# A change to a kernel

A Trainium2 kernel in Tile. Each change is traced through the code before it is run; then its result is given, and at the end why.

## The inputs

From the reference program:

~~~python
D_MODEL = 1024
BATCH = 1
SEQ = 512
DEPTH = 1
CONV_DIM = 512
CONV_WIDTH = 3
N_HEADS = 16
N_KV_HEADS = 4
HEAD_DIM = 64
GROUP = N_HEADS // N_KV_HEADS
CMP_LEN = 32
CMP_STRIDE = 16
CMP_HIDDEN = 256
SEL_LEN = 64
SEL_TOP = 16
WINDOW = 512
Q_BLOCK = 64
N_NSA_BRANCHES = 3
D_FF = -(-8 * D_MODEL // (3 * 256)) * 256
EPS = 1e-6
Q_COLS = N_HEADS * HEAD_DIM
KV_COLS = N_KV_HEADS * HEAD_DIM
IN_SIZES = (CONV_DIM, CONV_DIM, CONV_DIM, Q_COLS,
            KV_COLS, KV_COLS, KV_COLS, KV_COLS, KV_COLS, KV_COLS,
            N_NSA_BRANCHES * N_HEADS, D_MODEL, D_MODEL)
IN_COLS = sum(IN_SIZES)
N_MEM = 256
MLA_HEADS = 4
QK_NOPE = 128
QK_ROPE = 64
QK_HEAD = QK_NOPE + QK_ROPE
V_HEAD = 128
Q_LORA = 384
KV_LORA = 256
ROPE_THETA = 10000.0
Q_BLOCK_2 = 128
HG_HEADS = 4
HG_DK = 128
HG_DV = 128
HG_CHUNK = 64
MEM_HEADS = 4
MEM_HEAD_DIM = 128
MLA_WIDTH = MLA_HEADS * V_HEAD
HG_KWIDTH = HG_HEADS * HG_DK
HG_WIDTH = HG_HEADS * HG_DV
MEM_WIDTH = MEM_HEADS * MEM_HEAD_DIM
def setup_inputs(seed=0):
    out = dict(first_inputs(seed))
    for name, value in second_inputs(seed + 1).items():
        if name != "x":
            out[name + "_2"] = value
    return out
def setup_inputs(seed=0):
    import zlib
    import numpy as np
    out = dict(_drawn_inputs(seed))
    spreads = {}
    factors = {'cmp_pos_k': 8.0,
     'q_a_norm_2': 2.721,
     'mla_q_norm_2': 2.776,
     'mla_k_norm_2': 2.769,
     'hg_lb_logits_2': 8.0,
     'hg_out_norm_2': 3.986,
     'mem_q_norm_2': 3.381,
     'mla_out_norm_2': 3.414,
     'mem_out_norm_2': 3.598,
     'norm_ffn_2': 4.468}
    for name, (base, spread) in spreads.items():
        noise = np.random.default_rng([zlib.crc32(name.encode()), seed]).standard_normal(out[name].shape)
        drawn = base * np.exp(spread * noise) if base else spread * noise
        out[name] = __import__('jax').numpy.asarray(drawn.astype(out[name].dtype))
    for name, factor in factors.items():
        out[name] = (out[name] * factor).astype(out[name].dtype)
    return out
~~~

## The kernel

This version passes the check below. Parts that the changes do not touch are left out, as marked.

~~~python
import itertools
import math
from contextlib import ExitStack
import numpy as np
import concourse.bass as bass
import concourse.tile as tile
from concourse import mybir
F32 = mybir.dt.float32
F32R = mybir.dt.float32r
U8 = mybir.dt.uint8
I32 = mybir.dt.int32
AF = mybir.ActivationFunctionType
ALU = mybir.AluOpType
AX = mybir.AxisListType
PSUM = bass.MemoryType.PSUM
P = 128
S = 512
NT = S // P
D = 1024
KD = D // P
FF = 2816
NF = FF // P
EARLY = 3
FILL = [1, 0, 0, 0, 0, 0, 0, 1, 0, 0, 0, 1, 2, 2, 2, 2]
PLAIN = ((0, "g"), (0, "u"), (1, "g"), (1, "u"), (2, "g"), (3, "g"))
EPS = 1e-6
NEG = -1e30
GUARD = 1e29
LEVELS = (1, 2, 4, 8, 16, 32, 64)
MASKED = LEVELS[:5]
SHIFT = 1.5 * 2.0**23
def cut12(x):
    out = []
    for _ in range(3):
        e = 2.0 ** (math.floor(math.log2(x)) - 11)
        out.append(math.floor(x / e) * e)
        x -= out[-1]
    return out + [x]
class Stream:
    def __init__(self):
        self.unit, self.at, self.size = {}, {}, 0
    def add(self, name, a):
        self.unit[name] = a.reshape(P, -1)
    def lin(self, name, w, kts=None):
        k = w.shape[0] // P
        t = w.reshape(k, P, w.shape[1]).transpose(1, 0, 2)
        self.add(name, t if kts is None else t[:, kts])
    def quarters(self, name, w):
        k = w.shape[0] // P
        t = w.reshape(2, k // 2, P, 2, P).transpose(2, 3, 0, 1, 4)
        self.add(name, np.stack([t[:, i, j] for i, j in ((0, 1), (0, 0), (1, 0), (1, 1))], 1))
    def place(self, name):
        n = self.unit[name].shape[1]
        self.at[name] = self.size
        self.size += P * n
        return self.at[name], n
    def total(self):
        return sum(a.size for a in self.unit.values())
    def array(self):
        assert len(self.at) == len(self.unit)
        return np.concatenate([np.ascontiguousarray(self.unit[n]).reshape(-1) for n in self.at])
class Consts:
    def __init__(self):
        self.parts, self.at, self.n = [], {}, 0
    def add(self, name, a):
        a = np.ascontiguousarray(a, np.float32)
        self.at[name] = (self.n, a.shape[1])
        self.parts.append(a)
        self.n += a.shape[1]
    def vec(self, name, v):
        self.add(name, v.reshape(-1, P).T)
    def array(self):
        return np.ascontiguousarray(np.concatenate(self.parts, 1))
def layout(i):
    ws, cs = Stream(), Consts()
    w_in = i["w_in"][0]
    cut = np.cumsum([0, 512, 512, 512, 1024, 256, 256, 256, 256, 256, 256, 48, 1024, 1024])
    (wb, wc, wh, wq, wkc, wvc, wks, wvs, wkw, wvw, wgb, wgc, wga) = [
        w_in[:, cut[j] : cut[j + 1]] for j in range(13)
    ]
    for br, wv in ((0, wvs), (1, wvw)):
        w = np.concatenate([wv, wgb[:, 24 * br : 24 * br + 24]], 1)
        for half in range(2):
            ws.lin(f"v{br}{half}", w, slice(4 * half, 4 * half + 4))
    for k in range(KD):
        ws.add(f"first{k}", np.concatenate([wkc, wvc[:, :P]], 1)[k * P : k * P + P])
# ... lines 87 to 98 left out
    for t in range(4):
        for n, w in (("cc", wc), ("ch", wh), ("cb", wb)):
            ws.lin(f"{n}{t}", w[:, t * P : t * P + P])
    wco, wao, wo = i["w_conv_out"][0], i["w_attn_out"][0], i["w_o"][0]
    for t in range(8):
        c = slice(t * P, t * P + P)
        ws.lin(f"co{t}", wco[:, c])
        ws.lin(f"ao{t}", wao[:, c])
    for t in range(0, 8, 2):
        c = slice(t * P, t * P + 2 * P)
        ws.quarters(f"gc{t}", wgc[:, c])
        ws.quarters(f"ga{t}", wga[:, c])
    for t in range(8):
        ws.lin(f"wo{t}", wo[:, t * P : t * P + P])
    def ffn(n, wg, wu, wd):
        for t, m in ((t, m) for t in range(NF) for m in "gu"):
            w = wg if m == "g" else wu
            if (t, m) in PLAIN:
                ws.lin(f"{n}{m}{t}", w[:, t * P : t * P + P])
            elif t % 2 == 0:
                ws.quarters(f"{n}{m}{t}", w[:, t * P : t * P + 2 * P])
        for t in range(8):
            for h, k in enumerate((slice(0, 8), slice(8, 16), slice(16, 22))):
                ws.lin(f"{n}d{t}{h}", wd[:, t * P : t * P + P], k)
    ffn("f1", i["w_gate"][0], i["w_up"][0], i["w_down"][0])
# ... lines 124 to 130 left out
    for half in range(2):
        w = np.concatenate([whi[:, 256 * half : 256 * half + 256], wkr[:, 32 * half : 32 * half + 32]], 1)
        for m in range(2):
            ws.lin(f"hi{half}{m}", w, slice(4 * m, 4 * m + 4))
    for n, w in (("cq", wcq), ("ckv", wckv), ("hg", whg), ("mq", wmq)):
        for t in range(w.shape[1] // P):
            ws.lin(f"{n}{t}", w[:, t * P : t * P + P])
    wmem = j["w_mem_kv"][0]
    for t in range(4):
        ws.lin(f"mk{t}", wmem[:, t * P : t * P + P])
    for half in range(2):
        for m in range(2):
            ws.lin(f"mv{half}{m}", wmem[:, 512 + 256 * half : 768 + 256 * half], slice(4 * m, 4 * m + 4))
    for half in range(2):
        ws.lin(f"uq{half}", j["w_uq"][0][:, 384 * half : 384 * half + 384])
    wukv = j["w_ukv"][0].reshape(256, 4, 2, 128)
    for m in range(2):
        ws.lin(f"ukv{m}", wukv[:, :, m].reshape(256, 512))
    wout = j["w_out"][0]
    for n, r in (("oa", 0), ("or", 512), ("om", 1024)):
        for t in range(0, KD, 2):
            ws.lin(f"{n}{t}", wout[r : r + 512, t * P : t * P + 2 * P])
    ffn("f2", j["w_gate"][0], j["w_up"][0], j["w_down"][0])
    for n in ("norm_mix", "norm_ffn", "norm_mem", "q_a_norm", "kv_a_norm", "hg_out_norm", "mem_q_norm",
              "mem_k_norm", "mla_out_norm", "mem_out_norm"):
        cs.vec(n, j[n][0])
    cs.vec("lb0", j["hg_lb_logits"][0])
    cs.vec("lb1", j["hg_lb_logits"][1])
    for n in ("mla_q_norm", "mla_k_norm"):
        cs.vec(n, j[n][0][:128])
        cs.add(n + "_pe", np.broadcast_to(j[n][0][128:], (P, 64)))
    inv = 10000.0 ** (-np.arange(32) / 32.0)
    cs.add("inv_freq", np.broadcast_to(inv, (P, 32)))
    cs.vec("g_mix", i["g_mix"][0])
    cs.vec("g_ffn", i["g_ffn"][0])
    cs.vec("g_final", i["g_final"])
    cs.vec("conv_w", i["conv_w"][0])
    for c in "kv":
        p = i["cmp_pos_" + c][0].reshape(2, 16, 64).transpose(0, 2, 1).reshape(P, 16)
        cs.add("pos_" + c, p)
    cs.add("ident", np.eye(P))
    t = np.arange(P)
    cs.add("causal", np.concatenate([np.zeros((P, 384)), np.where(t[None] <= t[:, None], 0, NEG)], 1))
    tt, n = np.arange(S).reshape(NT, P).T, np.arange(32)
    cs.add("cmpneg", np.where(n * 16 + 31 <= tt[:, :, None], 0, -NEG).reshape(P, NT * 32))
    def tiles(a):
        return a.T.reshape(-1, P, a.shape[0])
    arrays = {
        "cs": cs.array(),
        "masks": np.concatenate(
            [(t // m % 2 == 0)[:, None] & (t[None] // m == t[:, None] // m + 1) for m in MASKED], 1
        ).astype(np.float32),
        "pos": np.ascontiguousarray(j["positions"].reshape(NT, P).T),
        "mt": np.ascontiguousarray(tiles(j["mem"][0])),
        "xt": np.ascontiguousarray(tiles(i["x"][0])),
    }
    return arrays, ws, cs.at
class Ring:
    def __init__(self, k, n):
        self.k, self.at = k, 0
        self.slots = [k.free2.pop(0) for _ in range(n)]
    def new(self, n, shape=(P, S), dt=F32):
        self.at += 1
        tag = self.slots[self.at % len(self.slots)]
        return self.k.sp.tile(list(shape), dt, tag=tag, name=self.k.name(n))
    def close(self):
        self.k.free2 += self.slots
class Kernel:
    def __init__(self, ctx, tc, d, ws, cat):
        self.tc, self.nc, self.d, self.ws = tc, tc.nc, d, ws
        self.n = 0
        self.wl_engine = tc.nc.vector
        self.side = ("T", 2)
        self.banks = 0
        e = ctx.enter_context
        self.cp = e(tc.tile_pool(name="const", bufs=1))
        self.wp = e(tc.tile_pool(name="weights", bufs=1))
        self.sp = e(tc.tile_pool(name="slots", bufs=1))
        self.pp = e(tc.tile_pool(name="psum", bufs=1, space=PSUM))
        self.free2 = [f"s{j}" for j in range(33)]
        self.free8 = [f"b{j}" for j in range(12)]
        self.tags = {}
        nc = self.nc
        ncs = d["cs"].shape[1]
        self.cst = self.cp.tile([P, ncs], F32, name="cst")
        self.cat = cat
        self.c = {k: self.cst[:, a : a + n] for k, (a, n) in cat.items()}
        self.ident = self.c["ident"]
        self.zero = self.cp.tile([P, 1], F32, name="zero")
        nc.gpsimd.memset(self.zero, 0.0)
        self.halfpi = self.cp.tile([P, 1], F32, name="halfpi")
        nc.vector.memset(self.halfpi, math.pi / 2)
        self.ones = self.cp.tile([P, 1], F32, name="ones")
        nc.vector.memset(self.ones, 1.0)
    def pair_masks(self):
        nc = self.nc
        self.masks = self.cp.tile([P, len(MASKED) * P], U8, name="masks")
        for j in range(2):
            w = len(MASKED) * P // 2
            t = self.new("masks")
            nc.scalar.dma_start(t[:, :w], self.d["masks"][:, j * w : j * w + w])
            nc.gpsimd.tensor_copy(self.masks[:, j * w : j * w + w], t[:, :w])
            self.free(t)
    def name(self, n):
        self.n += 1
        return f"{n}_{self.n}"
    def new(self, n, shape=(P, S), dt=F32, big=False):
        tag = (self.free8 if big else self.free2).pop(0)
        n = self.name(n)
        t = self.sp.tile(list(shape), dt, tag=tag, name=n)
        self.tags[id(t)] = (tag, big, t)
        return t
    def free(self, *ts):
        for t in ts:
            tag, big, _ = self.tags.pop(id(t))
            (self.free8 if big else self.free2).append(tag)
    def ring(self, n):
        return Ring(self, n)
    def misc(self, n, shape=(P, S), dt=F32):
        return self.rm.new(n, shape, dt)
    def new8(self, n, dt=F32):
        return self.new(n, (P, 4, S), dt, True)
    def ps(self, tag, bufs, shape=(P, S)):
        return self.pp.tile(list(shape), F32, tag=tag, bufs=bufs, name=self.name(tag))
    def small(self, n, w, bufs=1, dt=F32):
        n1 = self.name(n)
        return self.cp.tile([P, w], dt, tag=n1 if bufs == 1 else f"{n}{w}", bufs=bufs, name=n1)
    def load(self, name, *dims):
        nc = self.nc
        off, n = self.ws.place(name)
        raw = self.wp.tile([P, n], F32, tag="raw", bufs=2, name=self.name("raw"))
        nc.sync.dma_start(raw, self.d["ws"][off : off + P * n].rearrange("(p n) -> p n", p=P))
        wh = self.wp.tile([P, n], F32R, tag="wh", bufs=3, name=self.name("wh"))
        wl = self.wp.tile([P, n], F32R, tag="wl", bufs=3, name=self.name("wl"))
        nc.scalar.copy(wh, raw)
        if self.wl_engine is nc.gpsimd:
            nc.scalar.activation(wl, wh.bitcast(F32), AF.Copy, scale=-1.0)
            nc.gpsimd.dma_start(wl, raw, accum_op=ALU.add)
        else:
            nc.vector.tensor_sub(wl, raw, wh.bitcast(F32))
        k = n // dims[-1]
        return tuple(w.rearrange("p (k c) -> p k c", k=k) for w in (wh, wl))
    def mm3(self, out, a, b, first=True, last=True):
        mm = self.nc.tensor.matmul
        mm(out, a[0], b[0], start=first, stop=False)
        mm(out, a[0], b[1], start=False, stop=False)
        mm(out, a[1], b[0], start=False, stop=last)
    def lin(self, w, x, out=None, first=True, last=True, k0=0):
        if out is None:
            out = self.ps("mm", 3)
        k = w[0].shape[1]
        for j in range(k):
            self.mm3(out, (w[0][:, j], w[1][:, j]), x[k0 + j], first and j == 0, last and j == k - 1)
        return out
    def split(self, h, l, src):
        self.nc.scalar.copy(h, src)
        self.nc.vector.tensor_sub(l, src, h.bitcast(F32))
    def split_gain(self, h, l, src, g):
        self.nc.scalar.activation(h, src, AF.Copy, scale=g)
        self.nc.vector.scalar_tensor_tensor(l, src, g, h.bitcast(F32), op0=ALU.mult, op1=ALU.subtract)
    def parts(self, raw):
        q, n = raw.shape[1:]
        w = [self.wp.tile([P, q * n], F32R, tag=t, bufs=3, name=self.name(t)) for t in ("wh", "wl")]
        w = [a.rearrange("p (q n) -> p q n", q=q) for a in w]
        self.split(*w, raw)
        return [[a[:, j].rearrange("p (k c) -> p k c", c=P) for a in w] for j in range(q)]
    def product(self, out, w, x, part, first=True, last=True):
        for k, (h, l) in enumerate(x):
            self.mm3(
                out, [a[:, k] for a in w], (h[:, part], l[:, part]), first and k == 0, last and k == len(x) - 1
            )
    def halves(self, src, rb, gain, out, done=None):
        nc = self.nc
        W = S // 2
        rest = []
        for k in range(4):
            x1, x2, t12, t34 = (self.new("xs") for _ in range(4))
            for x, j in ((x1, k), (x2, k + 4)):
                a = src(j)
                nc.vector.scalar_tensor_tensor(x, a, gain[:, j : j + 1], rb, op0=ALU.mult, op1=ALU.mult)
                if done is not None:
                    done(a)
            h, l = (self.new("xp", (P, 7, W), F32R, True) for _ in range(2))
            out.append((h, l))
            self.split(h[:, 0], l[:, 0], x1[:, :W])
            self.split(h[:, 1:3], l[:, 1:3], x2.rearrange("p (a b) -> p a b", a=2))
            nc.gpsimd.tensor_sub(t12[:, :W], x1[:, W:], x1[:, :W])
# ... lines 318 to 328 left out
    def quarters(self, name):
        nc = self.nc
        off, n = self.ws.place(name)
        raw = self.new("raw", (P, 4, S), big=True)
        nc.sync.dma_start(raw, self.d["ws"][off : off + P * n].rearrange("(p n) -> p n", p=P))
        c, d = (self.wp.tile([P, j, S], F32, tag="raw", bufs=2, name=self.name("d")) for j in (2, 1))
        a01, a00, a10, a11 = (raw[:, j] for j in range(4))
        w = self.parts(raw[:, :2])
        nc.vector.tensor_sub(d[:, 0], a00, a10)
        nc.vector.tensor_add(a10, a10, a11)
        w += self.parts(raw[:, 2:])
        nc.gpsimd.tensor_sub(c[:, 1], a10, a00)
        nc.gpsimd.tensor_sub(c[:, 0], a01, c[:, 1])
        w += self.parts(c) + self.parts(d)
        self.free(raw)
        return w
    def winograd(self, w, x, out):
        nc = self.nc
        W = S // 2
# ... lines 348 to 353 left out
        self.product(p1[:, 0], a00, x, 0)
        nc.scalar.copy(half(out[0]), p1)
        p2 = self.bank()
        self.product(p2[:, 1], s1, x, 3)
# ... lines 358 to 367 left out
        self.product(p4[:, 0], s3, x, 5)
        add(half(out[1]), half(out[1]), p4[:, :1].to_broadcast([P, 2, W]))
    def bank(self):
        self.banks += 1
        ps = self.ps(*(("mm", 3), ("S", 2), ("mm", 3), ("S", 2), ("mm", 3), ("o", 1))[self.banks % 6])
        return ps.rearrange("p (a b) -> p a b", a=2)
    def operand(self, n, k, big=True):
        hold, out = [], []
        for j in range(0, k, 4):
            m = min(4, k - j)
            if big and m == 4 and len(self.free8) > 1:
                h, l = self.new8(n + "h", F32R), self.new8(n + "l", F32R)
                hold += [h, l]
# ... lines 381 to 386 left out
    def square_sum(self, acc, src, first, scale=1.0, last=False):
        nc = self.nc
        w = src.shape[1]
        if first:
            nc.scalar.activation(acc, src, AF.Square, scale=scale)
        else:
            t = self.new("sq")
            nc.scalar.activation(t[:, :w], src, AF.Square, scale=scale)
            (nc.vector if last else nc.gpsimd).tensor_add(acc, acc, t[:, :w])
            self.free(t)
    def sums(self, accs):
        out = self.ps(*self.side, (P, sum(a.shape[1] for a in accs) // P))
        t = 0
        for acc in accs:
            self.sum_into(out[:, t : t + acc.shape[1] // P], acc)
            t += acc.shape[1] // P
        return out
    def sum_into(self, out, acc):
        for t in range(out.shape[1]):
            self.nc.tensor.matmul(out[:, t : t + 1], acc[:, t * P : t * P + P], self.ones, start=True, stop=True)
    def rstd(self, sums, dim, pre=None, post=1.0):
        nc = self.nc
        n = int(np.prod(sums.shape[1:]))
        shape = list(sums.shape)
        def make(bufs=6, dt=F32):
            t = self.small("rs", n, bufs, dt)
            return t if len(shape) == 2 else t.rearrange("p (a b) -> p a b", b=shape[2])
        v, t, g = make(), make(), make(1, I32)
        if pre is None:
# ... lines 416 to 429 left out
    def bcast(self, r):
        n = r.shape[1]
        ps = self.ps(*self.side)
        for t in range(n):
            self.nc.tensor.transpose(ps[:, t * P : t * P + P], r[:, t : t + 1].to_broadcast([P, P]), self.ident)
        rb = self.new("rb")
        self.nc.scalar.copy(rb[:, : n * P], ps[:, : n * P])
        return rb
    def start(self):
        nc, c = self.nc, self.c
        n, nhold = self.operand("n", KD)
        out = [self.ps("S", 2), self.ps("S", 2), self.ps("o", 1)]
        acc = self.new("acc")
        small = self.cat["ident"][0]
        for k in range(KD):
            x = self.new("x")
            nc.sync.dma_start(x, self.d["xt"][k])
            if k == 0:
                nc.sync.dma_start(self.cst[:, :small], self.d["cs"][:, :small])
            wh, wl = self.load(f"first{k}", P)
            self.split_gain(*n[k], x, c["g_mix"][:, k : k + 1])
            for j, o in enumerate(out):
                self.mm3(o, (wh[:, j], wl[:, j]), n[k], k == 0, k == KD - 1)
            if k == 0:
                nc.scalar.activation(acc, x, AF.Square)
# ... lines 455 to 464 left out
    def block1(self):
# ... lines 466 to 468 left out
        gbr = self.cp.tile([P, NT, 3, 16], F32, name="gbr")
        V, blocks = [], {}
        values = self.values(n, rt, gbr, V)
        blk = self.blocks(n, rb, first, blocks)
        for step in [values] * 4 + [blk, values, blk, blk, values, values, blk, values]:
            next(step, None)
        bc32 = [self.new("bc") for _ in range(4)]
        fill = self.conv(n, rb, bc32)
# ... lines 477 to 480 left out
        for z in hold[1:]:
            nc.gpsimd.tensor_copy(z, self.zero.to_broadcast([P, S]))
        work, kq = self.keys_steps(0, n, rb), None
        for _ in range(4):
# ... lines 485 to 495 left out
        for h in range(16):
            g, hh = divmod(h, 4)
            if hh == 0 and g < 3:
                work = self.keys_steps(g + 1, n, rb)
            now, pv = soft, (pc, vc, V, o32)
            if hh < 3:
                soft = self.nsa_soft(h + 1, qg[:, hh + 1], kg, gbr)
            elif g < 3:
# ... lines 504 to 506 left out
                soft = self.nsa_soft(h + 1, qg[:, 0], kg, gbr)
            self.nsa_out(h, now, *pv)
            kq = next(work, None) or kq
            if hh == 2 and g < 3:
# ... lines 511 to 527 left out
        def source(k):
            x = self.new("x")
            nc.sync.dma_start(x, self.d["xt"][k])
            return x
# ... lines 532 to 612 left out
        ps = self.lin(self.load(f"kk{g}", P), n)
# ... lines 614 to 662 left out
        ps = self.ps("S", 2)
# ... lines 664 to 668 left out
        ps = self.ps("T", 2, (P, NT, 4, 32))
# ... lines 670 to 708 left out
                ps = self.ps("S", 2)[:, :w]
# ... lines 710 to 725 left out
    def nsa_out(self, h, pt, pc, vc, V, o32):
# ... lines 727 to 750 left out
        t = self.misc("t")
        nc.scalar.copy(t[me], po[other])
        nc.vector.tensor_add(o32[h // 8][me, (h // 2) % 4], po[me], t[me])
    def blocks(self, n, rb, first, out):
        nc = self.nc
        for ck in "kv":
# ... lines 757 to 760 left out
            for t in range(2):
                ps = first.pop(0) if first else self.lin(self.load(f"c{ck}{t}", P), n)
                for s in range(2):
                    r = slice(64 * s, 64 * s + 64)
                    pv = ps[r].rearrange("p (n l) -> p n l", l=16)
                    rv = rb[r].rearrange("p (n l) -> p n l", l=16)
                    nc.vector.tensor_mul(Bu[:64, 2 * t + s], pv, rv)
                    nc.vector.tensor_mul(Bu[64:, 2 * t + s, :31], pv[:, 1:], rv[:, 1:])
            Bp = B.rearrange("p a b -> p (a b)").rearrange("p (l m) -> p l m", l=16)
            nc.gpsimd.tensor_add(Bp, Bp, self.c["pos_" + ck].unsqueeze(2).to_broadcast([P, 16, P]))
            yield
            self.split(Bh, Bl, B)
# ... lines 773 to 775 left out
    def compress(self, blocks):
        nc = self.nc
        hid = {}
        for ck in "kv":
            ps = self.ps("mm", 3)
            for t in range(4):
                w = self.load(f"w1{ck}{t}", 256)
                for l in range(4):
                    x = [b[:, t, l * P : l * P + P] for b in blocks[ck]]
                    self.mm3(ps[:, :256], x, [a[:, l] for a in w], t == 0 and l == 0, t == 3 and l == 3)
                if t == 1:
                    yield
# ... lines 788 to 791 left out
            for j in range(2):
                nc.tensor.transpose(tp[:, j * P : j * P + P], g[:, j * P : j * P + P], self.ident)
            self.free(g)
            if ck == "k":
# ... lines 796 to 800 left out
        for j in range(2):
            x, xl = (self.new("hid", dt=F32R) for _ in range(2))
            src = tp[:, j * P : j * P + P].rearrange("p (g n) -> p g n", g=4).unsqueeze(2)
            v, lv = (a.rearrange("p (g r n) -> p g r n", g=4, r=4) for a in (x, xl))
            self.split(v, lv, src.to_broadcast([P, 4, 4, 32]))
            hid["v"] += [x, xl]
        kc, vc = yield
        w2 = self.load("w2", 192)
        ps = self.ps("mm", 3)
        for j in range(2):
            x = [hid["k"][0][:, a, j * P : j * P + P] for a in range(2)]
            self.mm3(ps[:, :P], [a[:, j, :P] for a in w2], x, j == 0, j == 1)
        self.split(*kc, ps[:, :P])
        h = hid["v"]
        ps = self.ps("mm", 3)
        for g in range(4):
            for j in range(2):
                x = [a[:, g * P : g * P + P] for a in h[2 * j : 2 * j + 2]]
                self.mm3(ps[:, g * 64 : g * 64 + 64], x, [a[:, j, P:] for a in w2], j == 0, j == 1)
        for hh in range(4):
            r = slice(32 * hh, 32 * hh + 32)
            v = vc[hh][r].rearrange("p (g c) -> p g c", g=4)
            pv = ps[r, :256].rearrange("p (g c) -> p g c", g=4)
            nc.scalar.copy(v[:, :, :64], pv)
            nc.vector.tensor_sub(v[:, :, 64:], pv, v[:, :, :64].bitcast(F32))
        self.free(*hid["k"], *hid["v"])
        yield
    def ffn(self, pre, x, gain, n, nhold, acc, done, half=None):
        nc = self.nc
        act, hold = [], []
        def split(ops):
            for t, o in enumerate(ops, len(act)):
                self.split(*o, u[t])
                self.free(u[t])
            act.extend(ops)
# ... lines 836 to 886 left out
        at = 2
        for t in range(KD):
            ps = None
            for j in range(3):
                w = self.load(f"{pre}d{t}{j}", P)
                while at < min(8 * j + 8, NF):
                    if at == len(act):
                        last += [self.new("a", dt=F32R) for _ in range(2)]
                        act.append(last[-2:])
# ... lines 896 to 903 left out
    def tables(self):
        nc, c = self.nc, self.c
        pi = self.cp.tile([P, NT], I32, name="posi")
# ... lines 907 to 912 left out
        nc.vector.tensor_mul(
            v(r), pf.unsqueeze(2).to_broadcast([P, NT, 32]), c["inv_freq"].unsqueeze(1).to_broadcast([P, NT, 32])
        )
        def whole(out, x, scale):
            nc.vector.tensor_scalar(y, x, scale, SHIFT, op0=ALU.mult, op1=ALU.add)
            nc.vector.tensor_scalar(out, y, SHIFT, None, op0=ALU.subtract)
# ... lines 919 to 935 left out
        for n in "qk":
# ... lines 937 to 939 left out
            for s in range(2):
                lo, hi = slice(32 * s, 32 * s + 32), slice(32 - 32 * s, 64 - 32 * s)
                gl, gh = (g[:, q].unsqueeze(1).to_broadcast([P, NT, 32]) for q in (lo, hi))
                nc.vector.tensor_mul(one[:, :, lo], v(cos), gl)
                nc.vector.scalar_tensor_tensor(
# ... lines 945 to 949 left out
    def rotate(self, out, x, one, two, tmp):
        nc = self.nc
        n = x.shape[1]
        t1, t2 = (tmp[:, j * 256 : j * 256 + n * 64].rearrange("p (n f) -> p n f", n=n) for j in range(2))
        nc.vector.tensor_mul(t1, x, one)
        nc.vector.tensor_mul(t2[:, :, :32], x[:, :, 32:], two[:, :, :32])
        nc.vector.tensor_mul(t2[:, :, 32:], x[:, :, :32], two[:, :, 32:])
        d = out.shape[2]
        t1, t2 = (t.unsqueeze(2).to_broadcast([P, n, d, 64]) for t in (t1, t2))
        nc.vector.tensor_add(out, t1, t2)
    def hgrn(self, n, rb, rt, fill):
# ... lines 961 to 964 left out
        nc.vector.tensor_sub(e1, c["lb1"], mx)
        nc.scalar.activation(lb, lb, AF.Exp)
        nc.scalar.activation(e1, e1, AF.Exp)
        nc.vector.tensor_add(e1, e1, lb)
        nc.vector.reciprocal(e1, e1)
        lbk = self.cp.tile([P, 8], F32, name="lbk")
        nc.vector.tensor_mul(lbk[:, :4], lb, e1)
        nc.vector.tensor_scalar(lbk[:, 4:], lbk[:, :4], -1.0, 1.0, op0=ALU.mult, op1=ALU.add)
        vh, vl = self.new8("vh", F32R), self.new8("vl", F32R)
        krs = self.new("kr", (P, 2, NT, 64))
        kr = krs[:, 0]
        for half in range(2):
            u = [self.load(f"hi{half}{m}", 288) for m in range(2)]
            for t in range(NT):
                ps = self.ps("mm", 3)
                for k in range(KD):
                    x = [a[:, t * P : t * P + P] for a in n[k]]
                    self.mm3(ps[:, :288], x, [a[:, k % 4] for a in u[k // 4]], k == 0, k == KD - 1)
                o = slice(256 * half, 256 * half + 256)
                self.split_gain(vh[:, t, o], vl[:, t, o], ps[:, :256], rt[:, t : t + 1])
                nc.vector.tensor_copy(kr[:, t, 32 * half : 32 * half + 32], ps[:, 256:288])
        self.rw2 = self.ring(8)
        fs, zs = self.new8("f"), [self.new8("z") for _ in range(2)]
        z = [zs[h // 2][:, 2 * (h % 2) : 2 * (h % 2) + 2] for h in range(4)]
        aa = self.new8("a")
        ds = []
        def diagonal(h):
            dc = self.small("dc", NT, 4)
            nc.vector.tensor_copy(dc, self.sums([ds[h]]))
            self.free(ds[h])
            nc.vector.tensor_mul(
                aa[:, h].rearrange("p (t c) -> p t c", t=NT),
                self.ident.unsqueeze(1).to_broadcast([P, NT, P]),
                dc.unsqueeze(2).to_broadcast([P, NT, P]),
            )
        sc = 128**-0.5
        for h in range(4):
            f = fs[:, h]
            ps = self.lin(self.load(f"hf{h}", P), n)
            nc.vector.tensor_mul(f, ps, rb)
            nc.scalar.activation(f, f, AF.Sigmoid)
            nc.vector.tensor_scalar(f, f, lbk[:, 4 + h : 5 + h], lbk[:, h : h + 1], op0=ALU.mult, op1=ALU.add)
            nc.gpsimd.tensor_scalar(z[h][:, 0], f, -sc, sc, op0=ALU.mult, op1=ALU.add)
        for h in range(4):
            ps = self.lin(self.load(f"hq{h}", P), n)
            q = z[h][:, 1]
            nc.vector.tensor_mul(q, ps, rb)
            nc.scalar.activation(q, q, AF.Silu)
            d = self.new("d")
            nc.gpsimd.tensor_mul(d, q, z[h][:, 0])
            nc.vector.tensor_mul(q, q, fs[:, h])
            ds.append(d)
            if h:
                diagonal(h - 1)
        next(fill)
        diagonal(3)
        return krs, vh, vl, zs, fs, z, aa
    def hgrn_level(self, m, h, z, fs, last=False):
        nc = self.nc
        nb = S // (2 * m)
        v = bass.AP(tensor=z[h].tensor, offset=z[h].offset, ap=[list(z[h].ap[0]), [2 * m, nb], [S + m, 2], [1, m]])
        wh, wl = self.rw2.new("Wh", dt=F32R), self.rw2.new("Wl", dt=F32R)
        self.split(*(w.rearrange("p (b two m) -> p b two m", two=2, m=m) for w in (wh, wl)), v)
        if not last:
            t = fs[:, h].rearrange("p (b two m) -> p b two m", two=2, m=m)[:, :, :, 0]
            for j, e in enumerate((nc.vector, nc.gpsimd)):
                e.tensor_mul(v[:, :, j], v[:, :, j], t[:, :, 1 - j : 2 - j].to_broadcast([P, nb, m]))
            nc.gpsimd.tensor_mul(t[:, :, 0], t[:, :, 0], t[:, :, 1])
        return wh, wl
    def hgrn_heads(self, vh, vl, fs, z, aa, fill):
        nc = self.nc
        for li, m in enumerate(LEVELS):
            if m in MASKED:
                mask = self.masks[:, li * P : li * P + P].unsqueeze(1).to_broadcast([P, NT, P])
            w = [self.hgrn_level(m, h, z, fs) for h in range(4)]
            if m > 1:
                next(fill)
                self.wl_engine = nc.gpsimd
            for h, (wh, wl) in enumerate(w):
                ps = self.ps(*(("S", 2), ("S", 2), ("o", 1), ("T", 2))[h])
                for t in range(NT):
                    o = slice(t * P, t * P + P)
                    self.mm3(ps[:, o], (wh[:, o], wl[:, o]), (wh[:, o], wl[:, o]))
                pv, av = ps.rearrange("p (t c) -> p t c", t=NT), aa[:, h].rearrange("p (t c) -> p t c", t=NT)
                if m in MASKED:
                    nc.vector.copy_predicated(av, mask, pv)
                else:
                    for o in range(0, P, 2 * m):
                        r, cc = slice(o, o + m), slice(o + m, o + 2 * m)
                        nc.scalar.copy(av[r, :, cc], pv[r, :, cc])
        for h in range(4):
            x, y = self.ps("T", 2), self.ps("T", 2)
            for m in (128, 256):
                wh, wl = self.hgrn_level(m, h, z, fs, m == 256)
                if m == 128:
                    jobs = [(x[:, 0:128], 0, 128, 256), (y[:, 256:384], 256, 384, 512)]
                else:
                    jobs = [(x[:, 128:384], 0, 256, 512), (y[:, 0:256], 128, 256, 512)]
                for o, s, t0, t1 in jobs:
                    self.mm3(o, (wh[:, s : s + P], wl[:, s : s + P]), (wh[:, t0:t1], wl[:, t0:t1]))
            parts = []
            for src in (aa[:, h], x[:, :384], y[:, :384]):
                ah, al = self.rw2.new("ah", dt=F32R), self.rw2.new("al", dt=F32R)
                w = src.shape[1]
                self.split(ah[:, :w], al[:, :w], src)
                parts.append((ah, al))
            po = self.ps("o", 1)
            v = lambda j: [a[:, j, h * P : h * P + P] for a in (vh, vl)]
            for t in range(NT):
                o = slice(t * P, t * P + P)
                self.mm3(po[:, o], v(t), [a[:, o] for a in parts[0]], t == 0, False)
            for n, (p, at, t0, w, j) in enumerate([(1, 0, 128, 384, 0), (2, 0, 256, 256, 1), (2, 256, 384, 128, 2)]):
                self.mm3(po[:, t0 : t0 + w], v(j), [a[:, at : at + w] for a in parts[p]], False, n == 2)
            nc.scalar.copy(z[h][:, 1], po)
        self.rw2.close()
    def mem_operand(self):
        nc, c = self.nc, self.c
        W = 256
        hold = [self.new("mem", (P, 2, W), F32R) for _ in range(KD)]
        ops = [(hold[k][:, 0], hold[k][:, 1]) for k in range(KD)]
        acc = self.new("acc")
        for k in range(KD):
            x = self.new("x")
            nc.sync.dma_start(x[:, :W], self.d["mt"][k])
            self.split_gain(*ops[k], x[:, :W], c["norm_mem"][:, k : k + 1])
            self.square_sum(acc[:, :W], x[:, :W], k == 0)
            self.free(x)
        return ops, hold, acc
    def mem_kv(self, ops, hold, r, rb, kk, vv):
        nc, c = self.nc, self.c
        W = 256
        gain = self.small("memgain", 1)
        nc.vector.tensor_mul(gain, c["mem_q_norm"], c["mem_k_norm"])
        raw = [self.new("mk") for _ in range(2)]
        sq = [self.new("mksq") for _ in range(2)]
        for h in range(4):
            ps = self.lin(self.load(f"mk{h}", P), ops, self.ps("mm", 3)[:, :W])
            o = slice(W * (h % 2), W * (h % 2) + W)
            nc.vector.tensor_mul(raw[h // 2][:, o], ps, rb[:, :W])
            nc.scalar.activation(sq[h // 2][:, o], raw[h // 2][:, o], AF.Square)
            yield
        self.free(rb)
        for half in range(2):
            u = [self.load(f"mv{half}{m}", 256) for m in range(2)]
            for t in range(2):
                ps = self.ps("mm", 3)
                for k in range(KD):
                    x = [a[:, t * P : t * P + P] for a in ops[k]]
                    self.mm3(ps[:, :W], x, [a[:, k % 4] for a in u[k // 4]], k == 0, k == KD - 1)
                o = slice(W * half, W * half + W)
                self.split_gain(vv[t][0][:, o], vv[t][1][:, o], ps[:, :W], r[:, t : t + 1])
            yield
        self.free(*hold)
        rk = self.rstd(self.sums(sq), 128)
        for j in range(2):
            rb = self.bcast(rk[:, 4 * j : 4 * j + 4])
            nc.vector.scalar_tensor_tensor(raw[j], raw[j], gain, rb, op0=ALU.mult, op1=ALU.mult)
            self.free(rb)
            self.split(*kk[j], raw[j])
        self.free(*raw, *sq)
        yield
    def mem_soft(self, h, q, f, kk):
        nc = self.nc
        kh, kl = kk[h // 2]
        o = slice(256 * (h % 2), 256 * (h % 2) + 256)
        pt = [self.rp.new("P") for _ in range(2)]
        sm = self.small("sm", 4, 8)
        for j in range(2):
            ps = self.ps("S", 2, (P, 2, 256))
            for i in range(2):
                t = 2 * j + i
                x = [a[:, t * P : t * P + P] for a in q]
                self.mm3(ps[:, i], x, (kh[:, o], kl[:, o]))
            mx = self.small("mx", 2, 8)
            nc.vector.tensor_reduce(mx, ps, op=ALU.max, axis=AX.X)
# ... lines 1140 to 1151 left out
    def mem_out(self, h, pt, vv):
        nc = self.nc
        po = self.ps("o", 1)
        for j in range(2):
            tp = self.ps("T", 2)
            for t in range(NT):
                a = 256 * (t % 2) + j * P
                nc.tensor.transpose(tp[:, t * P : t * P + P], pt[t // 2][:, a : a + P], self.ident)
            th, tl = self.rt.new("th", dt=F32R), self.rt.new("tl", dt=F32R)
            self.split(th, tl, tp)
            self.mm3(po, [a[:, h * P : h * P + P] for a in vv[j]], (th, tl), j == 0, j == 1)
        return po
    def mla_kv(self, ckv, rt, sckv, krs, kn, kp, vh, vl):
# ... lines 1165 to 1167 left out
        for t in range(NT):
            for m in range(2):
                ps = self.ps("mm", 3)
                for k in range(2):
                    x = [a[:, t * P : t * P + P] for a in ckv[k]]
                    self.mm3(ps, x, [a[:, k] for a in u[m]], k == 0, k == 1)
                if m == 0:
                    junk = self.new("junk")
# ... lines 1176 to 1190 left out
        nc.vector.tensor_reduce(skr, jv, op=ALU.add, axis=AX.X)
        self.rotate(kro.unsqueeze(2), kr, *self.rot["k"][:2], junk)
        self.free(junk, self.rot["k"][2])
        wide = lambda x: x.unsqueeze(2).to_broadcast([P, NT, 4])
        t1, t2 = self.small("t1", 4), self.small("t2", 4)
        nc.vector.tensor_mul(t1, rt, rt)
# ... lines 1197 to 1204 left out
        for t in range(NT):
# ... lines 1206 to 1209 left out
            nc.vector.tensor_mul(
                kp[:, t].rearrange("p (h d f) -> p h d f", h=4, d=2),
                kro[:, t].unsqueeze(1).unsqueeze(1).to_broadcast([P, 4, 2, 64]),
                fp[:, t].unsqueeze(2).unsqueeze(3).to_broadcast([P, 4, 2, 64]),
            )
        self.free(krs)
        yield
    def mla_q(self, cq, scq):
# ... lines 1218 to 1222 left out
        for t in range(NT):
            for half in range(2):
                ps = self.ps("mm", 3)[:, :384]
                for k in range(3):
                    x = [a[:, t * P : t * P + P] for a in cq[k]]
                    self.mm3(ps, x, [a[:, k] for a in u[half]], k == 0, k == 2)
                pv = ps.rearrange("p (h f) -> p h f", h=2)
                junk = self.new("junk")
                for h in range(2):
                    nc.scalar.activation(
                        junk[:, :192], pv[:, h], AF.Square, accum_out=sq[:, t, 2 * half + h : 2 * half + h + 1]
                    )
                qv = qn[:, t, 256 * half : 256 * half + 256].rearrange("p (h f) -> p h f", h=2)
                nc.scalar.copy(qv, pv[:, :, :128])
                ov = qp[:, t, 256 * half : 256 * half + 256].rearrange("p (h d f) -> p h d f", h=2, d=2)
                bc = lambda x: x[:, t : t + 1].to_broadcast([P, 2, 64])
                self.rotate(ov, pv[:, :, 128:], bc(one), bc(two), junk)
                self.free(junk)
            if t < NT - 1:
                yield
        self.free(qhold)
        yield qn, qp, self.rstd(sq, 192, scq.unsqueeze(2).to_broadcast([P, NT, 4]), 192**-0.5)
    def mla_turn(self, h, qn, qp, kn, kp, gain):
        nc = self.nc
        def turned(x):
            tp = self.ps("T", 2)
            for t in range(NT):
                nc.tensor.transpose(tp[:, t * P : t * P + P], x[:, t, h * P : h * P + P], self.ident)
            return tp, self.rq.new("xh", dt=F32R)
        kl, kpl, ql = (self.rq.new("xl", dt=F32R) for _ in range(3))
# ... lines 1253 to 1258 left out
        tp, qs = turned(qp)
        nc.scalar.copy(qs, tp)
        nc.vector.tensor_sub(qs[64:], tp[64:], qs[64:].bitcast(F32))
        return kh, kl, kph, kpl, qh, ql, qs
    def mla_soft(self, h, kh, kl, kph, kpl, qh, ql, qs, fq):
        nc = self.nc
        mm = nc.tensor.matmul
        hold = [self.rp.new("P") for _ in range(3)]
        pt = [hold[1][:, 384:], hold[2][:, :256], hold[1][:, :384], hold[0]]
        sm = self.small("sm", 4, 8)
        for i in range(NT):
            w = P * (i + 1)
            o = slice(i * P, i * P + P)
            ps = self.ps("S", 2)[:, :w]
            self.mm3(ps, (qh[:, o], ql[:, o]), (kh[:, :w], kl[:, :w]), True, False)
            mm(ps, qs[:, o], kph[:, :w], start=False, stop=False)
            mm(ps, qs[:, o], kpl[:, :w], start=False, stop=True)
# ... lines 1276 to 1290 left out
    def mla_out(self, h, pt, vh, vl):
        nc = self.nc
        po = self.ps("o", 1)
        for bank in ((0,), (1, 3), (2,)):
            tp = self.ps("T", 2)
            at, todo = 0, []
            for j in bank:
                todo.append((j, at))
                for i in range(j, NT):
                    nc.tensor.transpose(tp[:, at : at + P], pt[i][:, j * P : j * P + P], self.ident)
                    at += P
            th, tl = self.rt.new("th", dt=F32R), self.rt.new("tl", dt=F32R)
            self.split(th[:, :at], tl[:, :at], tp[:, :at])
            for j, a in todo:
                w = S - j * P
                v = [x[:, j, h * P : h * P + P] for x in (vh, vl)]
                self.mm3(po[:, j * P :], v, (th[:, a : a + w], tl[:, a : a + w]), j == 0, j == 2)
        return po
    def attended(self, po, y, gain, acc, h):
        self.split_gain(*y, po, gain[:, h : h + 1])
        self.square_sum(acc, po, h == 0, last=h == 3)
    def outs(self, name, y, done):
        for t in range(0, KD, 2):
            w = self.load(f"{name}{t}", 2 * P)
            ps = [self.lin([a[:, :, j * P : j * P + P] for a in w], y) for j in range(2)]
            for j in range(2):
                done(t + j, ps[j])
            yield
# ... lines 1319 to 1345 left out
        krs, vh, vl, zs, fs, z, aa = self.hgrn(n, rb, rt, fill)
# ... lines 1347 to 1351 left out
        sums = self.ps("S", 2, (P, 40))
# ... lines 1353 to 1402 left out
        def scaled(rb, engine=nc.gpsimd):
            def done(t, ps):
                o, xt = self.new("o"), x[t // 4][:, t % 4]
                nc.vector.tensor_mul(o, ps, rb[0])
                engine.tensor_add(xt, xt, o)
                self.free(o)
            return done
        def plain(t, ps):
            xt = x[t // 4][:, t % 4]
            nc.vector.tensor_add(xt, ps, xt)
# ... lines 1413 to 1481 left out
        def finish(t, ps):
            scaled(rbl, nc.vector)(t, ps)
            xt = x[t // 4][:, t % 4]
            self.split_gain(*n[t], xt, c["norm_ffn"][:, t : t + 1])
            self.square_sum(acc, xt, t == 0, last=t == KD - 1)
# ... lines 1487 to 1489 left out
        def done(t, ps):
            xt = x[t // 4][:, t % 4]
            nc.vector.tensor_add(xt, ps, xt)
            nc.sync.dma_start(self.d["out"][t], xt)
        self.ffn("f2", x, c["norm_ffn"], n, nhold, acc, done)
    def run(self):
# ... lines 1496 to 1498 left out
        gain = self.cp.tile([P, KD], F32, name="gain12")
# ... lines 1500 to 1528 left out
        def final():
            for t in range(KD):
                ht = h[t // 4][:, t % 4]
                nc.vector.scalar_tensor_tensor(ht, ht, c["g_final"][:, t : t + 1], rb, op0=ALU.mult, op1=ALU.mult)
            self.free(rb)
        self.block2(h, n2, n2hold, rt, mkv, memkv, final)
def program(tc, d, ws, cat):
    with ExitStack() as ctx:
        Kernel(ctx, tc, d, ws, cat).run()
def kernel(**inputs):
# ... lines 1539 to 1543 left out
    for n, a in arrays.items():
        feed[f"in_{n}_dram"] = a
        d[n] = nc.dram_tensor(f"in_{n}_dram", a.shape, mybir.dt.from_np(a.dtype), kind="ExternalInput").ap()
    d["ws"] = nc.dram_tensor("in_ws_dram", (ws.total(),), F32, kind="ExternalInput").ap()
    d["out"] = nc.dram_tensor("out_0_dram", (KD, P, S), F32, kind="ExternalOutput").ap()
# ... lines 1549 to 1554 left out
~~~

## The check

Each version is built for the chip and then run in the instruction-level simulator with its race detector on. The run must end, and the outputs must be finite and agree with the reference within bounds. A version can fail by a data race, a semaphore race, a deadlock, NaN or inf, wrong values, a read of memory that it has not written, or a refusal by the build. The simulator fills memory that was never written with NaN and refuses most reads of bytes that still belong to an earlier tile. Tile gives a tile its slot at its first write; tiles of one tag take their slots in the order in which the code first writes them, while other ready work may be reordered; a deadlock over slots is found when the kernel is built.

## Change 1, to the kernel above

~~~diff
--- before.py
+++ after.py
@@ -269,7 +269,7 @@
         else:
             nc.vector.tensor_sub(wl, raw, wh.bitcast(F32))
         k = n // dims[-1]
-        return tuple(w.rearrange("p (k c) -> p k c", k=k) for w in (wh, wl))
+        return tuple(w.rearrange("p (k c) -> p k c", k=k) for w in (raw.bitcast(F32R), wl))
     def mm3(self, out, a, b, first=True, last=True):
         mm = self.nc.tensor.matmul
         mm(out, a[0], b[0], start=first, stop=False)
~~~

### Trace

1. The diff has one hunk, in `load`. The returned high part changes from `wh` to `raw.bitcast(F32R)`; `wl` stays. Tags concerned: `raw` (bufs=2), `wh` and `wl` (bufs=3). No shape, PSUM bank or pool size changes. `wh` is still written and still read to form `wl`.

2. Are the bytes written under that name? `nc.sync.dma_start(raw, ...)` fills all `n` columns, and `raw` is [P, n] like `wh`, so the `"p (k c) -> p k c"` view has the same shape. Four-byte elements stay four bytes. There is no unwritten read here, and the matmul's dependency on the DMA falls on the same tile.

3. What values arrive? `mm3` sums a0·b0 + a0·b1 + a1·b0. Formerly a0 was the rounded `wh` and a1 = raw − wh. Now a0 holds raw bits read as float32r. If TensorE reduces them itself as the copy does, the sum is as before. If it uses them in full, wl is counted twice, an error near one part in 2^12 or smaller. The Trainium skill does not say how unrounded bits in a float32r operand are treated, nor whether the builder insists on a rounded producer. Both H and F remain possible from this step.

4. How long does `raw` now live? Before, its last readers were the copy and either `tensor_sub` or the accumulating DMA, all inside `load`. Now its last reader is the last matmul with that weight. Question: can more than two loaded weights be live at once? `wh` and `wl` had three slots for that lifetime, while `raw` has two.

5. Short lifetimes first. In `start`, `first0`, `first1`, ..., `first7` are each used by three `mm3` calls before the next load: two slots suffice. `hgrn` holds `hi00`, `hi01` through four t trips with no yield, then `hi10`, `hi11`: two live, each pair ending before the next. `mem_kv` does the same with `mv`. These close.

6. Weights held over a yield: `mla_q` uses `u[half]` for half 0 and 1 in every t, with `if t < NT - 1: yield`. At t=0 both halves are read; the generator then yields, and t=1, 2, 3 read both again. Two raws thus stay live over three yields. The lines that load `u` and the driver are left out, but the layout has exactly `uq0` and `uq1`, of 3·384 = 1152 columns each.

7. The same pattern in `block1`: the steps are `[values] * 4 + [blk, values, blk, blk, values, values, blk, values]`, eight `values` steps for two branches of NT=4 and units `v{br}0`, `v{br}1`. The body of `values` is left out; with one step per tile, branch 1's t=0 is the fifth, and its two units stay needed until the eighth. The printed part of `blocks` pops `first`, which `start` fills from three PSUM tiles: k takes two, v takes one, and v with t=1 calls `self.load("cv1", P)`. With one yield after the product and one after the split, v begins at the third `blk`, between the fifth and sixth `values`.

8. Slots at that point: raw slots 0 and 1 hold `v10` and `v11`, with readers still to come. `cv1` needs a third raw, so its DMA waits for the release of `v10`, whose last matmul is traced at the eighth `values` step. Can that matmul run ahead? Other ready work may be reordered, but first writes within a tag keep code order. `cv1`'s output is `self.ps("mm", 3)`, and `mla_q` shows its products also on "mm". If `values` uses "mm", its t=1 output comes behind `cv1`'s output, which waits for `cv1`'s raw: a cycle. The PSUM tag in `values` is left out. In `mla_q` it is printed as `self.ps("mm", 3)[:, :384]`, so any `lin(load(...))` between two of its yields closes the cycle with printed tags.

9. Other users of tag `raw`: `quarters` takes `c` and `d` there, needing both slots at once. If a pair is held while `quarters` runs, the same wait arises. When weights are not held, `c` and `d` simply wait for earlier matmuls, which finish.

10. Ranking: a slot cycle is found at the build, before values are compared. The leading fault is the lifetime of `raw` in two slots against three formerly available; next a refusal of the unrounded float32r operand, then wrong values. The left-out drivers keep this short of certain. The forecast is a deadlock over the `raw` tag.

Verdict before the run: it deadlocks (chance of passing: 8 in 100).

### Result

The version deadlocked.

~~~text
DeadlockException: Deadlock detected!
Tile x_975_4226 (needed by I-4227, InstDMACopy from kernel.py::530) is waiting for a slot of tag 's29' of pool 'slots' (bufs=1); all of that tag's slots are held by cmp_95_605.
Tile x_976_4229 (needed by I-4230, InstDMACopy from kernel.py::530) is waiting for a slot of tag 's30' of pool 'slots' (bufs=1); all of that tag's slots are held by cmp_96_606.
Tile raw_79_474 (needed by I-475, InstDMACopy from kernel.py::262) is waiting for a slot of tag 'raw' of pool 'weights' (bufs=2); all of that tag's slots are held by raw_68_423, raw_71_429.
If the tiles on a line above must be live at the same time, raise bufs= for their tag or give some of them another tag.
  line 1549, in kernel: with tile.TileContext(nc) as tc:
~~~

## Why change 1 failed

Another version passed the same check. Against the failing version (the hunks that bear on the fault; 4 others are left out):

~~~diff
--- before.py
+++ after.py
@@ -269,7 +271,7 @@
         else:
             nc.vector.tensor_sub(wl, raw, wh.bitcast(F32))
         k = n // dims[-1]
-        return tuple(w.rearrange("p (k c) -> p k c", k=k) for w in (raw.bitcast(F32R), wl))
+        return tuple(w.rearrange("p (k c) -> p k c", k=k) for w in (wh, wl))
     def mm3(self, out, a, b, first=True, last=True):
         mm = self.nc.tensor.matmul
         mm(out, a[0], b[0], start=first, stop=False)
~~~

`return tuple(... for w in (raw.bitcast(F32R), wl))` makes two of the three matmuls of each `mm3` with a loaded weight readers of `raw`. Its slot is then held until the last of these for that weight, not until the end of the short work inside `load`. `raw` has `bufs=2`, while `wh`, which carried that lifetime in the passing kernel, has `bufs=3`.

The message shows raw_68 and raw_71 holding both slots while raw_79 waits. One `load` takes three names, so the holders are consecutive loads with five names before the third. Likely they are `v10` and `v11`, and raw_79 is `cv1`. Between the fifth and sixth `values` steps, `blk` reaches the load of `cv1`, while three tiles still need the pair. About one tile's 24 matmuls fit between ids 429 and 474.

The release therefore needs matmuls traced after the `cv1` load. That these queue behind `cv1`, probably through the `mm` tag, is likely; the body of `values` is left out. The lines on s29 and s30 are likely a consequence.

Deciding rule: Tile first-writes one tag's tiles in code order, and a slot frees only after its tile's last use, here a read by a matmul. This comes from the stated check and the message.

The repair returns `(wh, wl)` again, which cures it.

On a chip. The build stops while the instructions are being ordered, so no program exists and nothing reaches a chip.

The trace in hindsight. The forecast was right. Steps 4, 7 and 8 decided it: two `raw` slots under a lifetime that had three, with `cv1` loaded while `v10` and `v11` are still needed; the name and id gaps agree. Steps 6, 7 and 8 rested on left-out lines: the loading and driving of `mla_q`, the second yield of `blocks`, and the body of `values` with its PSUM tag, which the message does not name. The result points to the pair in `block1` as enough, but does not settle the `mla_q` case or the doubt about `quarters`. Step 3's doubts, unrounded bits as a float32r operand and `wl` counted twice, remain not run; the passing version has neither, since it returns `wh`.

To carry over. When a change makes later instructions read a staging tile in place of its copy, compare the staging tag's `bufs` with the number of such tiles live at once, counting loads made by interleaved generators between two of a holder's yields.
